# A change to a kernel

A Trainium2 kernel in Tile. Each change is traced through the code before it is run; then its result is given, and at the end why.

## The inputs

From the reference program:

~~~python
D_MODEL = 1024
BATCH = 1
SEQ = 512
DEPTH = 2
N_META = 16
CHUNK = 64
META_PAD = CHUNK - N_META
CONV_K = 4
D_FF = 2816
LRU_WIDTH = D_MODEL // 4
LRU_HEADS = 4
LRU_BLOCK = LRU_WIDTH // LRU_HEADS
LRU_C = 8.0
SSD_HEADS = 8
SSD_HEADDIM = 64
SSD_INNER = SSD_HEADS * SSD_HEADDIM
SSD_GROUPS = 2
SSD_HPG = SSD_HEADS // SSD_GROUPS
SSD_STATE = 64
SSD_CONV_DIM = SSD_INNER + 2 * SSD_GROUPS * SSD_STATE
DN_HEADS = 4
DN_DK = 64
DN_DV = 64
DN_CONV_DIM = DN_HEADS * (2 * DN_DK + DN_DV)
MIX_WIDTH = LRU_WIDTH + SSD_INNER + DN_HEADS * DN_DV
IN_SIZES = (LRU_WIDTH, LRU_WIDTH,
            SSD_INNER, SSD_CONV_DIM, SSD_HEADS,
            DN_CONV_DIM, DN_HEADS * DN_DV, DN_HEADS, DN_HEADS)
D_IN = sum(IN_SIZES)
IN_OFFSETS = [int(s) for s in np.cumsum(IN_SIZES)[:-1]]
DEEPNORM_ALPHA = (2 * DEPTH) ** 0.25
DEEPNORM_BETA = (8 * DEPTH) ** -0.25
FFN_RES = 0.5
LN_EPS = 1e-5
RMS_EPS = 1e-6
kernel_name = 'hymba_deepnorm_lru_ssd_deltanet_macaron'
F32 = jnp.float32
~~~

The reference program's inputs, by name, type and shape:

~~~text
x: float32 [1, 512, 1024]
meta: float32 [16, 1024]
ln_g: float32 [2, 3, 1024]
ln_b: float32 [2, 3, 1024]
ffn_w_gate: float32 [2, 2, 1024, 2816]
ffn_w_up: float32 [2, 2, 1024, 2816]
ffn_w_down: float32 [2, 2, 2816, 1024]
w_in: float32 [2, 1024, 2832]
lru_conv_w: float32 [2, 4, 256]
lru_conv_b: float32 [2, 256]
lru_w_a: float32 [2, 4, 64, 64]
lru_b_a: float32 [2, 256]
lru_w_x: float32 [2, 4, 64, 64]
lru_b_x: float32 [2, 256]
lru_lambda: float32 [2, 256]
ssd_conv_w: float32 [2, 4, 768]
ssd_conv_b: float32 [2, 768]
ssd_dt_bias: float32 [2, 8]
ssd_a_log: float32 [2, 8]
ssd_d: float32 [2, 8]
ssd_norm_w: float32 [2, 512]
dn_conv_w: float32 [2, 4, 768]
dn_a_log: float32 [2, 4]
dn_dt_bias: float32 [2, 4]
dn_norm_w: float32 [2, 64]
w_out: float32 [2, 1024, 1024]
~~~

## The kernel

This version passes the check below. Parts that the changes do not touch are left out, as marked.

~~~python
from contextlib import ExitStack
import concourse.bass as bass
import concourse.tile as tile
from concourse import mybir
from concourse._compat import with_exitstack
from concourse.masks import make_identity
F32 = mybir.dt.float32
F32R = mybir.dt.float32r
I32 = mybir.dt.int32
AF = mybir.ActivationFunctionType
ALU = mybir.AluOpType
AX = mybir.AxisListType
P = 128
D = 1024
KD = 8
FF = 2816
NF = 22
META = 16
NTOK = (272, 256)
ALPHA = 4.0 ** 0.25
C_FFN = 0.25 / ALPHA
C_MIX = 1.0 / ALPHA
LN_EPS = 1e-5 / (ALPHA * ALPHA)
RMS_EPS = 1e-6
HID_BUFS = 11
GROUPS = (3, 3, 3, 3, 3, 3, 2, 2)
ROW_LN_G, ROW_LN_B = 0, 48
ROW_LCW, ROW_LCB, ROW_LBA, ROW_LBX, ROW_LAM = 96, 112, 116, 120, 124
ROW_SCW, ROW_SCB, ROW_SNW, ROW_DCW, ROW_DNW = 128, 176, 188, 196, 244
NROW = 246
class Trunk:
    def __init__(self, ctx, tc, ins, out):
        self.ctx, self.tc, self.nc = ctx, tc, tc.nc
        self.ins, self.out = ins, out
        pool = lambda name, bufs, **kw: ctx.enter_context(tc.tile_pool(name=name, bufs=bufs, **kw))
        self.cp = pool("cp", 1)
        self.wr = pool("wr", 3)
        self.wh = pool("wh", 6)
        self.hp = pool("hp", 1)
        self.hid = pool("hid", HID_BUFS)
        self.wk = pool("wk", 2)
        self.mx = pool("mx", 1)
        self.ap = pool("ap", 2)
        self.dr = pool("dr", 1, space=bass.MemoryType.DRAM)
        self.psg = pool("psg", 3, space=bass.MemoryType.PSUM)
        self.psd = pool("psd", 2, space=bass.MemoryType.PSUM)
# ... lines 47 to 49 left out
    def tl(self, pool, shape, tag, dt=F32, **kw):
        self.n_alloc += 1
        return pool.tile(list(shape), dt, tag=tag, name=f"{tag}_{self.n_alloc}", **kw)
    def consts(self):
        nc, ins = self.nc, self.ins
        self.ident = self.tl(self.cp, [P, P], "ident")
        make_identity(nc, self.ident)
        self.onesd = self.tl(self.cp, [P, P], "onesd")
        nc.vector.memset(self.onesd, 1.0 / D)
        self.hh = [self.tl(self.hp, [P, KD, n], f"hh{u}", F32R) for u, n in enumerate(NTOK)]
        self.hl = [self.tl(self.hp, [P, KD, n], f"hl{u}", F32R) for u, n in enumerate(NTOK)]
        self.acc = [None, None]
        self.res = [self.tl(self.dr, [P, KD, n], f"res{u}") for u, n in enumerate(NTOK)]
        self.par = self.tl(self.cp, [P, NROW], "par")
        self.ones = self.tl(self.cp, [P, P], "ones")
        nc.gpsimd.memset(self.ones, 1.0)
        self.tri = self.tl(self.cp, [P, P], "tri")
        nc.gpsimd.affine_select(self.tri, self.ones, pattern=[[1, P]], compare_op=ALU.is_ge, fill=0.0, base=0, channel_multiplier=-1)
        self.bd = self.block_ones(64, "bd")
        self.bdtri = self.tl(self.cp, [P, P], "bdtri")
        nc.gpsimd.tensor_tensor(self.bdtri, self.tri, self.bd, ALU.mult)
        self.tri2 = self.tl(self.cp, [P, 64], "tri2")
        nc.gpsimd.tensor_tensor(self.tri2, self.bdtri[:, 0:64], self.bdtri[:, 64:128], ALU.add)
        self.eye2 = self.tl(self.cp, [P, 64], "eye2")
        nc.gpsimd.tensor_tensor(self.eye2, self.ident[:, 0:64], self.ident[:, 64:128], ALU.add)
        self.mask = []
        for k in (1, 2, 4, 8, 16, 32):
            m = self.block_ones(2 * k, f"mask{k}")
            v = m.rearrange("p (b c) -> p b c", c=2 * k)
            nc.gpsimd.memset(v[:, :, :k], 0.0)
            nc.gpsimd.affine_select(m, m, pattern=[[2 * k, P // (2 * k)], [0, 2 * k]], compare_op=ALU.is_ge, fill=0.0, base=k - 1, channel_multiplier=-1)
            self.mask.append(m)
        self.pm = self.tl(self.cp, [P, 1], "pm")
        nc.vector.tensor_reduce(self.pm, self.eye2[:, 0:META], axis=AX.X, op=ALU.add)
        self.halo = self.tl(self.cp, [P, 14, 3], "halo")
        self.lcar = self.tl(self.cp, [P, 2], "lcar")
    def block_ones(self, c, tag):
        nc = self.nc
        t = self.tl(self.cp, [P, P], tag)
        pat = [[-c, P // c], [0, c]]
        nc.gpsimd.affine_select(t, self.ones, pattern=pat, compare_op=ALU.is_ge, fill=0.0, base=0, channel_multiplier=1)
        pat = [[c, P // c], [0, c]]
        nc.gpsimd.affine_select(t, t, pattern=pat, compare_op=ALU.is_ge, fill=0.0, base=c - 1, channel_multiplier=-1)
        return t
    def load_params(self):
        nc, ins = self.nc, self.ins
# ... lines 96 to 109 left out
        for r0, src in rows:
# ... lines 111 to 128 left out
        def row(nm, n):
            t = self.tl(self.cp, [P, n], nm)
            nc.gpsimd.dma_start(t, ins[nm].rearrange("l h -> (l h)").partition_broadcast(P))
            return t
# ... lines 133 to 136 left out
        def halves(nm, n):
            r = row(nm, 2 * n)
            t = self.tl(self.cp, [P, n], nm + "_h")
            for h in range(2):
                nc.vector.tensor_copy(t[64 * h:64 * h + 64], r[64 * h:64 * h + 64].rearrange("p (n h) -> p n h", h=2)[:, :, h])
            return t
# ... lines 143 to 147 left out
    def load_gates(self, l):
        nc, ins = self.nc, self.ins
        self.wgate = self.tl(self.cp, [P, 2, 2, P], "wgate")
        nc.gpsimd.memset(self.wgate, 0.0)
        for gi, nm in enumerate(("lru_w_a", "lru_w_x")):
            for h in range(2):
                src = ins[nm][l].rearrange("(k h) i o -> h i k o", h=2)[h]
                nc.gpsimd.dma_start(self.wgate[64 * h:64 * h + 64, gi, :, 64 * h:64 * h + 64], src)
# ... lines 156 to 191 left out
    def new_acc(self, u):
        self.acc[u] = self.tl(self.ap, [P, KD, 272], "acc")[:, :, :NTOK[u]]
    def slab(self, src, ncol=P):
        nc = self.nc
        raw = self.tl(self.wr, [P, KD, P], "wr")
        srcs = src if isinstance(src, list) else [(0, src)]
        for c0, s in srcs:
            nc.sync.dma_start(raw[:, :, c0:c0 + s.shape[2]], s)
        hi = self.tl(self.wh, [P, KD, P], "wh", F32R)
        lo = self.tl(self.wh, [P, KD, P], "wl", F32R)
        nc.scalar.copy(hi[:, :, :ncol], raw[:, :, :ncol])
        nc.vector.tensor_tensor(lo[:, :, :ncol], raw[:, :, :ncol], hi[:, :, :ncol].bitcast(F32), ALU.subtract)
        return hi, lo
    def gemm(self, out, terms):
        mm = []
        for wh, wl, xh, xl in terms:
            mm.append((wh, xh))
        for wh, wl, xh, xl in terms:
            mm.append((wl, xh))
            mm.append((wh, xl))
        for i, (w, x) in enumerate(mm):
            self.nc.tensor.matmul(out, w, x, start=(i == 0), stop=(i == len(mm) - 1))
    def split(self, hi, lo, src):
        self.nc.scalar.copy(hi, src)
        self.nc.vector.tensor_tensor(lo, src, hi.bitcast(F32), ALU.subtract)
    def ffn(self, l, j, off=(0, 0)):
        nc, ins = self.nc, self.ins
        wg, wu, wd = ins["ffn_w_gate"][l, j], ins["ffn_w_up"][l, j], ins["ffn_w_down"][l, j]
        N = [n - o for n, o in zip(NTOK, off)]
        X = [[(self.hh[u][:, k, off[u]:], self.hl[u][:, k, off[u]:]) for k in range(KD)] for u in range(2)]
        slabs = {}
        def col_slab(w, nm, f):
            if (nm, f) not in slabs:
                slabs[nm, f] = self.slab(w[:, f * P:f * P + P].rearrange("(k p) c -> p k c", p=P))
            return slabs[nm, f]
        hidden = {}
        def gate_up(f, u):
# ... lines 229 to 242 left out
            hidden[f, u] = h
        def down(fs, u, first):
            n = N[u]
            for m in range(KD):
# ... lines 247 to 264 left out
        for g, ng in enumerate(GROUPS):
# ... lines 266 to 280 left out
            else:
                for u in range(2):
# ... lines 283 to 285 left out
                    yield u
    def rsqrt(self, y, v, tmp):
        nc = self.nc
        nc.vector.tensor_scalar(y.bitcast(I32), v.bitcast(I32), 1, None, ALU.logical_shift_right)
        nc.vector.tensor_scalar(y.bitcast(I32), y.bitcast(I32), -1, 0x5F3759DF, ALU.mult, ALU.add)
        for _ in range(3):
            nc.vector.tensor_tensor(tmp, y, y, ALU.mult)
            nc.vector.scalar_tensor_tensor(tmp, tmp, -0.5, v, ALU.mult, ALU.mult)
            nc.vector.scalar_tensor_tensor(y, tmp, 1.5, y, ALU.add, ALU.mult)
    def layer_norm(self, u, row, off=0, final=False, keep=False):
# ... lines 296 to 314 left out
        blocks = []
# ... lines 316 to 320 left out
        nb = len(blocks)
# ... lines 322 to 339 left out
        for m in range(KD):
            nc.vector.scalar_tensor_tensor(a[m], a[m], g[m], rp, ALU.mult, ALU.mult)
            if final:
                nc.scalar.activation(a[m], a[m], AF.Identity, bias=b[m])
                continue
            hi = self.hh[u][:, m, off:]
            nc.scalar.activation(hi, a[m], AF.Identity, bias=b[m])
            nc.vector.scalar_tensor_tensor(self.hl[u][:, m, off:], a[m], b[m], hi.bitcast(F32), ALU.add, ALU.subtract)
        if keep:
            for m in range(KD):
                nc.gpsimd.tensor_tensor(a[m], self.hh[u][:, m].bitcast(F32), self.hl[u][:, m].bitcast(F32), ALU.add)
            nc.sync.dma_start(self.res[u], self.acc[u])
    def col(self, r):
        return self.par[:, r:r + 1]
    def project(self, l, u, cols):
        w = self.ins["w_in"][l]
        srcs, c = [], 0
        for c0, n in cols:
            srcs.append((c, w[:, c0:c0 + n].rearrange("(k p) c -> p k c", p=P)))
            c += n
        hi, lo = self.slab(srcs, ncol=c)
        ps = self.tl(self.psg, [P, 512], "g")[:c, :NTOK[u]]
        self.gemm(ps, [(hi[:, k, :c], lo[:, k, :c], self.hh[u][:, k], self.hl[u][:, k]) for k in range(KD)])
        return ps
    def conv(self, u, idx, ps, wrow, kt, brow=None, dst=None):
        nc = self.nc
        n = NTOK[u]
        raw = self.tl(self.wk, [P, 3 + 272], "fh")
        if u == 0:
            nc.gpsimd.memset(raw[:, 0:3], 0.0)
        else:
            nc.gpsimd.tensor_copy(raw[:, 0:3], self.halo[:, idx])
        nc.scalar.copy(raw[:, 3:3 + n], ps)
        cv = self.tl(self.wk, [P, 272], "fs")[:, :n] if dst is None else dst
        nc.scalar.activation(cv, ps, AF.Identity, scale=self.col(wrow + 3 * kt), bias=0.0 if brow is None else self.col(brow))
        for j in (2, 1, 0):
            nc.vector.scalar_tensor_tensor(cv, raw[:, j:j + n], self.col(wrow + j * kt), cv, ALU.mult, ALU.add)
        if u == 0:
            nc.gpsimd.tensor_copy(self.halo[:, idx], raw[:, n:n + 3])
        return cv
    def silu2(self, x, n, dst=None, tag=None):
        nc = self.nc
        t = self.tl(self.wk, [P, 272], "ft")[:, :n]
        nc.scalar.activation(t, x, AF.Tanh)
        return t
    def small_times(self, l, u):
        nc = self.nc
        n = NTOK[u]
        ps = self.project(l, u, [(1792, 8), (2824, 8)])
        sm = self.tl(self.mx, [16, 272], "sm")
        nc.scalar.copy(sm[:, :n], ps)
        return sm
    def blocks(self, u):
        return [(0, META), (META, P), (META + P, P)] if u == 0 else [(0, P), (P, P)]
    def dn_project(self, l, u):
        nc = self.nc
        n = NTOK[u]
        kqs, vs = [], []
        for bi, (o, w) in enumerate(self.blocks(u)):
# ... lines 399 to 421 left out
    def dn_times(self, l, u, sm):
        nc = self.nc
        nc_ = 5 if u == 0 else 4
        T = lambda nm, **kw: self.tl(self.mx, [P, 5, 2], "dt_" + nm, **kw)[:, :nc_]
        ps = self.tl(self.psd, [P, 512], "d")
# ... lines 427 to 450 left out
        nc.vector.tensor_tensor(xa, xa, bc(self.d_dtb), ALU.add)
        g = T("g", bufs=2)
        self.softplus(g, xa, [P, nc_, 2])
        nc.vector.tensor_tensor(g, g, bc(self.d_a), ALU.mult)
        if u == 0:
            nc.vector.tensor_scalar(g[:, 0], g[:, 0], self.pm, None, ALU.mult)
        ps = self.tl(self.psd, [P, 512], "d")
        w2 = nc_ * 2
        pg = ps[:, :w2].rearrange("p (c j) -> p c j", j=2)
        pt = ps[:, 64:64 + w2].rearrange("p (c j) -> p c j", j=2)
        nc.tensor.matmul(pg, self.bdtri, g, start=True, stop=True)
        nc.tensor.matmul(pt, self.bd, g, start=True, stop=True)
        gcs, ne, dend, etot = T("gcs", bufs=2), T("ne", bufs=2), T("dend", bufs=2), T("etot", bufs=2)
        nc.vector.tensor_copy(gcs, pg)
        nc.scalar.activation(ne, pg, AF.Exp)
        nc.vector.tensor_scalar(ne, ne, -1.0, None, ALU.mult)
        nc.vector.tensor_tensor(dend, pt, gcs, ALU.subtract)
        nc.vector.tensor_scalar(dend, dend, 0.0, None, ALU.min)
        nc.scalar.activation(dend, dend, AF.Exp)
        nc.scalar.activation(etot, pt, AF.Exp)
        return dict(beta=beta, g=g, gcs=gcs, ne=ne, dend=dend, etot=etot)
    def dn_block(self, l, u, bi, kq, v, tm, ot, sq):
        nc = self.nc
        o, w = self.blocks(u)[bi]
        nch = 1 if w < P else 2
        cu = bi if (u == 0 and bi == 0) else (2 * bi - 1 if u == 0 else 2 * bi)
        units = [(p, c) for p in range(2) for c in range(nch)]
        t4 = lambda a: a[:, cu:cu + nch].rearrange("p c j -> p j c")
        H2 = lambda: self.tl(self.hid, [P, 2, 2, P], "hid")
        S1 = lambda tag, bufs: self.tl(self.mx, [P, 2, 2, 64], tag, bufs=bufs)
        gl = H2()
        pg = self.tl(self.psd, [P, 512], "d")[:, :256].rearrange("p (j c t) -> p j c t", j=2, c=2)
        for p, c in units:
            nc.vector.tensor_scalar(gl[:, p, c], self.bd, tm["g"][:, cu + c, p:p + 1], None, ALU.mult)
            nc.tensor.matmul(pg[:, p, c], gl[:, p, c], self.tri2, start=True, stop=True)
        kbd = H2()
        nc.gpsimd.memset(kbd, 0.0)
        for h in range(2):
            r = slice(64 * h, 64 * h + 64)
            nc.gpsimd.tensor_copy(kbd[r, :, :nch, 64 * h:64 * h + 64], kq[r, :, :nch, 0])
        em = S1("d_e", 2)
        eg = S1("d_eg", 1)
        V = lambda a: a[:, :, :nch]
        bc = lambda a: t4(a).unsqueeze(3).to_broadcast([P, 2, nch, 64])
        nc.vector.tensor_tensor(V(em), V(pg), bc(tm["gcs"]), ALU.subtract)
        nc.vector.tensor_scalar(V(em), V(em), 0.0, None, ALU.min)
        nc.scalar.activation(V(em), V(em), AF.Exp)
        nc.scalar.activation(V(eg), V(pg), AF.Exp)
        tri = self.tri2.unsqueeze(1).to_broadcast([P, 2, 64])
        for p in range(2):
            nc.gpsimd.tensor_tensor(em[:, p, :nch], em[:, p, :nch], tri[:, :nch], ALU.mult)
        qd = S1("d_qd", 2)
        nc.gpsimd.tensor_tensor(V(qd), kq[:, :, :nch, 1], V(eg), ALU.mult)
        pk = self.tl(self.psd, [P, 512], "d").rearrange("p (j c s t) -> p j c s t", j=2, c=2, s=2)
        for p, c in units:
            nc.tensor.matmul(pk[:, p, c], kbd[:, p, c], kq[:, p, c].rearrange("p s t -> p (s t)"), start=True, stop=True)
        at = S1("d_at", 2)
        nc.vector.tensor_tensor(V(at), pk[:, :, :nch, 1], V(em), ALU.mult)
        ss = self.tl(self.mx, [P, 4, 2, 2], "d_ss", bufs=2)
        dg = S1("d_eg", 1)
        eye = self.eye2.unsqueeze(1).to_broadcast([P, nch, 64])
        for p in range(2):
            nc.vector.tensor_tensor(dg[:, p, :nch], pk[:, p, :nch, 0], eye, ALU.mult)
        s0, cb, irk, tmp = (ss[:, i, :, :nch] for i in range(4))
        nc.vector.tensor_reduce(s0, V(dg), axis=AX.X, op=ALU.add)
        nc.vector.tensor_scalar(s0, s0, RMS_EPS, None, ALU.add)
        nc.vector.reciprocal(cb, s0)
        nc.vector.tensor_tensor(cb, cb, t4(tm["beta"]), ALU.mult)
        self.rsqrt(irk, s0, tmp)
        nc.vector.tensor_tensor(irk, irk, s0, ALU.mult)
        eb = S1("d_eg", 1)
        nc.vector.tensor_tensor(V(eb), V(em), cb.unsqueeze(3).to_broadcast([P, 2, nch, 64]), ALU.mult)
        nn = H2()
        nc.gpsimd.memset(nn, 0.0)
        for h in range(2):
            r = slice(64 * h, 64 * h + 64)
            nc.vector.tensor_tensor(nn[r, :, :nch, 64 * h:64 * h + 64], pk[r, :, :nch, 0], eb[r, :, :nch], ALU.mult)
        kd = H2()
        px = self.tl(self.psd, [P, 512], "d").rearrange("p (j c t) -> p j c t", j=2, c=2)
        for p, c in units:
            nc.tensor.transpose(px[:, p, c], kbd[:, p, c], self.ident)
        bc2 = lambda a: a.unsqueeze(3).to_broadcast([P, 2, nch, P])
        nc.vector.tensor_tensor(V(kd), V(px), bc2(t4(tm["dend"])), ALU.mult)
        vt = S1("d_vt", 2)
        px = self.tl(self.psd, [P, 512], "d")[:, :256].rearrange("p (j c t) -> p j c t", j=2, c=2)
        for p, c in units:
            for h in range(2):
                r = slice(64 * h, 64 * h + 64)
                nc.tensor.matmul(px[r, p, c], v[r, p, c], self.ident[r, r], start=True, stop=True)
        nc.vector.tensor_tensor(V(vt), V(px), irk.unsqueeze(3).to_broadcast([P, 2, nch, 64]), ALU.mult)
        def masked(m):
            t = H2()
            for p in range(2):
                nc.gpsimd.tensor_tensor(t[:, p, :nch], nn[:, p, :nch], m.unsqueeze(1).to_broadcast([P, nch, P]), ALU.mult)
            return t
        eye4 = self.ident.unsqueeze(1).to_broadcast([P, nch, P])
        x = y = None
        for lv in range(6):
            cm = masked(self.mask[lv])
            pw = self.tl(self.psd, [P, 512], "d").rearrange("p (j c t) -> p j c t", j=2, c=2)
            for p, c in units:
                nc.tensor.matmul(pw[:, p, c], cm[:, p, c], self.ident if x is None else x[:, p, c], start=True, stop=True)
            if lv < 2:
                wm = H2()
            for p in range(2):
                nc.vector.tensor_tensor(wm[:, p, :nch], eye4, pw[:, p, :nch], ALU.subtract)
            if x is None:
                x = wm
                y = H2()
                for p in range(2):
                    nc.gpsimd.tensor_tensor(y[:, p, :nch], eye4, cm[:, p, :nch], ALU.subtract)
                continue
            if lv < 5:
                px = self.tl(self.psd, [P, 512], "d").rearrange("p (j c t) -> p j c t", j=2, c=2)
                for p, c in units:
                    nc.tensor.matmul(px[:, p, c], y[:, p, c], wm[:, p, c], start=True, stop=True)
                nc.scalar.copy(V(x), V(px))
            py = self.tl(self.psd, [P, 512], "d").rearrange("p (j c t) -> p j c t", j=2, c=2)
            for p, c in units:
                nc.tensor.matmul(py[:, p, c], wm[:, p, c], y[:, p, c], start=True, stop=True)
            nc.scalar.copy(V(y), V(py))
        for c in range(nch):
            t0 = 0 if w < P else 64 * c
            tn = META if w < P else 64
            for p in range(2):
                tc_ = lambda a: a[:, cu + c, p:p + 1]
                s_old = self.dstate[p]
                ps = self.tl(self.psd, [P, 512], "d")
                r = self.tl(self.mx, [P, 64], "d_r", bufs=2)
                if s_old is None:
                    rr = vt[:, p, c]
                else:
                    nc.tensor.matmul(ps[:, 0:64], kbd[:, p, c], s_old, start=True, stop=True)
                    nc.vector.scalar_tensor_tensor(r, ps[:, 0:64], tc_(tm["ne"]), vt[:, p, c], ALU.mult, ALU.add)
                    rr = r
                nc.tensor.matmul(ps[:, 64:128], y[:, p, c], rr, start=True, stop=True)
                wv = self.tl(self.mx, [P, 64], "d_w", bufs=2)
                nc.vector.tensor_scalar(wv, ps[:, 64:128], cb[:, p, c:c + 1], None, ALU.mult)
                nc.tensor.matmul(ps[:, 128:192], kd[:, p, c], wv, start=True, stop=True)
                s_new = self.tl(self.mx, [P, 64], f"d_s{p}", bufs=3)
                if s_old is None:
                    nc.vector.tensor_copy(s_new, ps[:, 128:192])
                else:
                    nc.vector.scalar_tensor_tensor(s_new, s_old, tc_(tm["etot"]), ps[:, 128:192], ALU.mult, ALU.add)
                self.dstate[p] = s_new
                for h in range(2):
                    rs = slice(64 * h, 64 * h + 64)
                    po = ps[rs, 192:192 + tn]
                    if s_old is not None:
                        nc.tensor.matmul(po, s_old[rs], qd[rs, p, c, :tn], start=True, stop=False)
                    nc.tensor.matmul(po, wv[rs], at[rs, p, c, :tn], start=s_old is None, stop=True)
                nc.scalar.copy(ot[p][:, o + t0:o + t0 + tn], ps[:, 192:192 + tn])
        qq = S1("d_eg", 1)
        nc.scalar.activation(V(qq), kq[:, :, :nch, 1], AF.Square)
        pq = self.tl(self.psd, [P, 512], "d")
        for p in range(2):
            lh = qq[:, p, 0, :w] if w < P else qq[:, p].rearrange("p c t -> p (c t)")
            nc.tensor.matmul(pq[:w, 2 * p:2 * p + 2], lh, self.bd[:, 0:128:64], start=True, stop=True)
        nc.vector.tensor_copy(sq[:w, bi, 0], pq[:w, 0:4])
    def bcast_rows(self, u, sel):
        ps = self.tl(self.psm, [P, 512], "m")[:, :NTOK[u]]
        for bi, (o, w) in enumerate(self.blocks(u)):
            cols = sel(bi, w)
            m = P // len(cols)
            for i, c in enumerate(cols):
                self.nc.tensor.matmul(ps[m * i:m * i + m, o:o + w], c.to_broadcast([w, m]), self.ident[:w, :w], start=True, stop=True)
        return ps
    def out_split(self, u, k, o):
        n = NTOK[u]
        self.split(self.hh[u][:, k], self.hl[u][:, k], o)
    def dn_finish(self, l, u, ot, sq, gates):
        nc = self.nc
        n = NTOK[u]
        nb = len(self.blocks(u))
        po = self.tl(self.psm, [P, 512], "m")
        for p in range(2):
            q = self.tl(self.wk, [P, 272], "lq")[:, :n]
            nc.scalar.activation(q, ot[p], AF.Square)
            for bi, (o, w) in enumerate(self.blocks(u)):
                nc.tensor.matmul(po[:w, bi * 4 + 2 * p:bi * 4 + 2 * p + 2], q[:, o:o + w], self.bd[:, 0:128:64], start=True, stop=True)
        for bi, (o, w) in enumerate(self.blocks(u)):
            nc.vector.tensor_copy(sq[:w, bi, 1], po[:w, bi * 4:bi * 4 + 4])
        T = lambda i: sq[:, :nb, i]
        rq, a2, tmp = T(2), T(3), T(4)
# ... lines 635 to 647 left out
    def silu_gate(self, l, u, c0, tag):
        nc = self.nc
        n = NTOK[u]
        ps = self.project(l, u, [(c0, P)])
        t = self.tl(self.wk, [P, 272], "ft")[:, :n]
        nc.scalar.activation(t, ps, AF.Tanh, scale=0.5)
        g = self.tl(self.wk, [P, 272], tag)[:, :n]
        nc.vector.scalar_tensor_tensor(g, t, 1.0, ps, ALU.add, ALU.mult)
        return g
    def ssd_project(self, l, u, big):
        nc = self.nc
        n = NTOK[u]
        res = []
        for i, t in enumerate((4, 5, 0, 1, 2, 3)):
            ps = self.project(l, u, [(1024 + t * P, P)])
            cv = self.conv(u, t, ps, ROW_SCW + l * 24 + t, 6, ROW_SCB + l * 6 + t)
            th = self.silu2(cv, n)
            d = big[:, i, :n]
            nc.vector.scalar_tensor_tensor(d, th, 1.0, cv, ALU.add, ALU.mult)
            res.append(d)
        return res[2:], res[0], res[1]
    def ssd_times(self, l, u, sm):
        nc = self.nc
        bl = self.blocks(u)
        nb = len(bl)
        T = lambda nm, j=8, **kw: self.tl(self.mx, [P, 3, j], "st_" + nm, **kw)[:, :nb]
        ps = self.tl(self.pss, [P, 512], "s")
        x = T("x")
        nc.vector.memset(x, 0.0)
        for bi, (o, w) in enumerate(bl):
            nc.tensor.transpose(ps[:w, bi * 16:bi * 16 + 16], sm[:, o:o + w], self.ident[:16, :16])
        for bi, (o, w) in enumerate(bl):
            nc.vector.tensor_copy(x[:w, bi], ps[:w, bi * 16:bi * 16 + 8])
        bc = lambda a: a[:, 8 * l:8 * l + 8].unsqueeze(1).to_broadcast([P, nb, 8])
        nc.vector.tensor_tensor(x, x, bc(self.s_dtb), ALU.add)
        dt = T("dt", bufs=2)
        self.softplus(dt, x, [P, nb, 8])
        adt = T("adt", bufs=2)
        nc.vector.tensor_tensor(adt, dt, bc(self.s_a), ALU.mult)
        ps = self.tl(self.pss, [P, 512], "s")
        pc = ps[:, :nb * 8].rearrange("p (b h) -> p b h", h=8)
        pt = ps[:, 64:64 + nb * 8].rearrange("p (b h) -> p b h", h=8)
        nc.tensor.matmul(pc, self.tri, adt, start=True, stop=True)
        for bi, (o, w) in enumerate(bl):
            nc.tensor.matmul(pt[:, bi], self.ones[:w], adt[:w, bi], start=True, stop=True)
        cs, dtd, tot = T("cs", bufs=2), T("dtd", bufs=2), T("tot", 4, bufs=2)
        nc.vector.tensor_copy(cs, pc)
        nc.vector.tensor_tensor(dtd, pt, cs, ALU.subtract)
        nc.vector.tensor_scalar(dtd, dtd, 0.0, None, ALU.min)
        nc.scalar.activation(dtd, dtd, AF.Exp)
        nc.vector.tensor_tensor(dtd, dtd, dt, ALU.mult)
        for g in range(2):
            r = slice(64 * g, 64 * g + 64)
            nc.scalar.activation(tot[r], pt[r, :, 4 * g:4 * g + 4], AF.Exp)
        return dict(dt=dt, adt=adt, cs=cs, dtd=dtd, tot=tot)
    def ssd_block(self, l, u, bi, xs, B, C, tm):
        nc = self.nc
        o, w = self.blocks(u)[bi]
        last = u == 1 and bi == 1
        S2 = lambda tag, bufs: self.tl(self.mx, [P, 512], tag, bufs=bufs)
        px = self.tl(self.pss, [P, 512], "s")
        for j in range(4):
            nc.tensor.transpose(px[:w, j * P:j * P + P], xs[j][:, o:o + w], self.ident)
        xt, xd = S2("s_xt", 1), S2("s_xd", 1)
        hv = lambda a: a[:w].rearrange("p (h c) -> p h c", h=8)
        bc = lambda a: a[:w, bi].unsqueeze(2).to_broadcast([w, 8, 64])
        nc.vector.tensor_tensor(hv(xt), hv(px), bc(tm["dt"]), ALU.mult)
        if not last:
            nc.vector.tensor_tensor(hv(xd), hv(px), bc(tm["dtd"]), ALU.mult)
        pb = self.tl(self.pss, [P, 512], "s")
        if not last:
            nc.tensor.transpose(pb[:w, 0:P], B[:, o:o + w], self.ident)
        pb2 = [pb, self.tl(self.pss, [P, 512], "s")]
        for g in range(2):
            r = slice(64 * g, 64 * g + 64)
            nc.tensor.matmul(pb2[g][:w, P:P + w], B[r, o:o + w], C[r, o:o + w], start=True, stop=True)
        bt = self.tl(self.mx, [P, P], "s_bt", bufs=1)
        if not last:
            nc.scalar.copy(bt[:w], pb[:w, 0:P])
        sm_ = self.tl(self.mx, [P, 2, P], "s_sm", bufs=1)
        for g in range(2):
            nc.vector.tensor_tensor(sm_[:w, g, :w], pb2[g][:w, P:P + w], self.tri[:w, :w], ALU.mult)
        M = []
        ce = S2("s_ce", 1).rearrange("p (h t) -> p h t", h=4)
        for g in range(2):
            pg = self.tl(self.pss, [P, 512], "s").rearrange("p (h t) -> p h t", h=4)
            for h in range(4):
                lh = tm["adt"][:w, bi, 4 * g + h:4 * g + h + 1].to_broadcast([w, P])
                nc.tensor.matmul(pg[:, h, :w], lh, self.tri[:w, :w], start=True, stop=True)
            m = S2("s_m", 2).rearrange("p (h t) -> p h t", h=4)
            for h in range(4):
                nc.vector.tensor_scalar(m[:w, h, :w], pg[:w, h, :w], tm["cs"][:w, bi, 4 * g + h:4 * g + h + 1], 0.0, ALU.subtract, ALU.min)
            r = slice(64 * g, 64 * g + 64)
            if self.sstate is not None:
                nc.scalar.activation(ce[r, :, :w], pg[r, :, :w], AF.Exp)
            nc.scalar.activation(m[:w, :, :w], m[:w, :, :w], AF.Exp)
            nc.gpsimd.tensor_tensor(m[:w, :, :w], m[:w, :, :w], sm_[:w, g, :w].unsqueeze(1).to_broadcast([w, 4, w]), ALU.mult)
            M.append(m)
        if self.sstate is not None:
            nc.vector.tensor_tensor(ce[:, :, :w], ce[:, :, :w], C[:, o:o + w].unsqueeze(1).to_broadcast([P, 4, w]), ALU.mult)
        py2 = [self.tl(self.pss, [P, 512], "s").rearrange("p (j t) -> p j t", j=4) for _ in range(2)]
        for h in range(8):
            g, hh = divmod(h, 4)
            r = slice(64 * g, 64 * g + 64)
            dst = py2[g][64 * (h % 2):64 * (h % 2) + 64, hh // 2, :w]
            st = self.sstate
            if st is not None:
                nc.tensor.matmul(dst, st[r, hh * 64:hh * 64 + 64], ce[r, hh, :w], start=True, stop=False)
            nc.tensor.matmul(dst, xt[:w, h * 64:h * 64 + 64], M[g][:w, hh, :w], start=st is None, stop=True)
        for j in range(4):
            v = xs[j][:, o:o + w]
# ... lines 759 to 773 left out
    def ssd_finish(self, l, u, xs):
# ... lines 775 to 777 left out
        nb = len(bl)
        po = self.tl(self.psm, [P, 512], "m")
        for g in range(2):
            q = []
            for j in (2 * g, 2 * g + 1):
                t = self.tl(self.wk, [P, 272], "lq")[:, :n]
                nc.scalar.activation(t, xs[j], AF.Square)
                q.append(t)
            nc.gpsimd.tensor_tensor(q[0], q[0], q[1], ALU.add)
            for bi, (o, w) in enumerate(bl):
                nc.tensor.matmul(po[:w, bi * 2 + g:bi * 2 + g + 1], q[0][:, o:o + w], self.ones[:, 0:1], start=True, stop=True)
        sv = self.tl(self.mx, [P, 3, 3, 2], "s_sv", bufs=2)
        v, y, tmp = (sv[:, i, :nb] for i in range(3))
        nc.vector.memset(v, 1.0)
        for bi, (o, w) in enumerate(bl):
            nc.vector.tensor_scalar(v[:w, bi], po[:w, bi * 2:bi * 2 + 2], 0.25 / 256, RMS_EPS, ALU.mult, ALU.add)
        self.rsqrt(y, v, tmp)
        for g in range(2):
            rb = self.bcast_rows(u, lambda bi, w: [sv[:w, 1, bi, g:g + 1]])
            for j in (2 * g, 2 * g + 1):
                nc.vector.scalar_tensor_tensor(xs[j], xs[j], self.col(ROW_SNW + 4 * l + j), rb, ALU.mult, ALU.mult)
                self.out_split(u, 2 + j, xs[j])
    def lru(self, l, u):
        nc = self.nc
        n = NTOK[u]
        L = lambda tag: self.tl(self.wk if tag[0] == "l" and tag[1] != "_" else self.mx, [P, 272], tag)[:, :n]
        hs = []
        for k in range(2):
            ps = self.project(l, u, [(k * P, P)])
            uc = L("l_u")
            self.conv(u, 6 + k, ps, ROW_LCW + l * 8 + k, 2, ROW_LCB + l * 2 + k, dst=uc)
            gt = []
            for gi, row in ((0, ROW_LBA), (1, ROW_LBX)):
                pg = self.tl(self.psm, [P, 512], "m")[:, :n]
                nc.tensor.matmul(pg, self.wgate[:, gi, k], uc, start=True, stop=True)
                e = L(("ls", "ls2")[gi])
                nc.vector.tensor_scalar(e, pg, self.col(row + 2 * l + k), -87.0, ALU.add, ALU.max)
                nc.scalar.activation(e, e, AF.Exp, scale=-1.0)
                nc.vector.tensor_scalar(e, e, 1.0, None, ALU.add)
                nc.vector.reciprocal(e, e)
                gt.append(e)
            r, i = gt
            nc.gpsimd.tensor_tensor(i, i, uc, ALU.mult)
            c8 = self.c8[:, 2 * l + k:2 * l + k + 1]
            a, th = L("lq"), L("l_t")
            nc.scalar.activation(a, r, AF.Exp, scale=c8)
            nc.scalar.activation(th, r, AF.Tanh, scale=c8)
            nc.gpsimd.tensor_tensor(r, a, a, ALU.mult)
            nc.vector.scalar_tensor_tensor(r, r, 1.0, th, ALU.add, ALU.mult)
            nc.vector.tensor_scalar(r, r, -1.0, 1e-37, ALU.mult, ALU.max)
            self.rsqrt(th, r, uc)
            nc.gpsimd.tensor_tensor(r, r, th, ALU.mult)
            nc.gpsimd.tensor_tensor(i, i, r, ALU.mult)
            h = self.tl(self.mx, [P, 272], "l_h", bufs=4)[:, :n]
            nc.vector.tensor_tensor_scan(h, a, i, 0.0 if u == 0 else self.lcar[:, k:k + 1], ALU.mult, ALU.add)
            if u == 0:
                nc.gpsimd.tensor_copy(self.lcar[:, k:k + 1], h[:, n - 1:n])
            hs.append(h)
        return hs
    def lru_finish(self, l, u, hs):
        nc = self.nc
# ... lines 839 to 849 left out
    def mixer(self, l):
# ... lines 851 to 855 left out
        for u in range(2):
            n = NTOK[u]
            sm = self.small_times(l, u)
            kqs, vs = self.dn_project(l, u)
            tm = self.dn_times(l, u, sm)
            big = self.tl(self.ap, [P, KD, 272], "acc")
            ot = [big[:, 6 + p, :n] for p in range(2)]
            sq = self.tl(self.mx, [P, 3, 5, 4], "d_sq", bufs=2)
            nc.vector.memset(sq, 1.0)
            for bi in range(len(self.blocks(u))):
                self.dn_block(l, u, bi, kqs[bi], vs[bi], tm, ot, sq)
            xs, B, C = self.ssd_project(l, u, big)
            ts = self.ssd_times(l, u, sm)
            for bi in range(len(self.blocks(u))):
                self.ssd_block(l, u, bi, xs, B, C, ts)
            hs = self.lru(l, u)
            st.append((ot, sq, xs, hs))
        for u in range(2):
            ot, sq, xs, hs = st[u]
            self.lru_finish(l, u, hs)
            gates = [self.silu_gate(l, u, 2568 + p * P, "fh") for p in range(2)]
            for j in range(4):
                z = self.silu_gate(l, u, 512 + j * P, "fs")
                nc.gpsimd.tensor_tensor(xs[j], xs[j], z, ALU.mult)
            for k in range(2):
                self.out_split(u, k, hs[k])
            self.dn_finish(l, u, ot, sq, gates)
            self.ssd_finish(l, u, xs)
    def mix_out(self, l, u, off=0):
        nc = self.nc
        n = NTOK[u] - off
        w = self.ins["w_out"][l]
        self.new_acc(u)
        nc.sync.dma_start(self.acc[u], self.res[u])
        for m in range(KD):
            hi, lo = self.slab(w[:, m * P:m * P + P].rearrange("(k p) c -> p k c", p=P))
            ps = self.tl(self.psg, [P, 512], "g")[:, :n]
            self.gemm(ps, [(hi[:, k], lo[:, k], self.hh[u][:, k, off:], self.hl[u][:, k, off:]) for k in range(KD)])
            a = self.acc[u][:, m, off:]
            nc.vector.scalar_tensor_tensor(a, ps, C_MIX, a, ALU.mult, ALU.add)
    def store(self, u):
        nc = self.nc
        off = META if u == 0 else 0
        for b in range(2):
            o = self.tl(self.wr, [P, KD, P], "wr")
            for q in range(2):
                ps = self.tl(self.pss, [P, 512], "s")
                for k in range(4):
                    nc.tensor.transpose(ps[:, k * P:k * P + P], self.acc[u][:, q * 4 + k, off + b * P:off + b * P + P], self.ident)
                nc.vector.tensor_copy(o[:, q * 4:q * 4 + 4, :], ps.rearrange("p (k c) -> p k c", k=4))
            r0 = u * 256 + b * P
            nc.sync.dma_start(self.out[0, r0:r0 + P, :], o.rearrange("p k c -> p (k c)"))
# ... lines 908 to 948 left out
_INS = ['x', 'meta', 'ln_g', 'ln_b', 'ffn_w_gate', 'ffn_w_up', 'ffn_w_down', 'w_in',
# ... lines 950 to 952 left out
def kernel(**inputs):
# ... lines 954 to 960 left out
    for name in _INS:
        a = _np.ascontiguousarray(inputs[name])
        arrays[f"in_{name}_dram"] = a
        ins[name] = nc.dram_tensor(f"in_{name}_dram", a.shape, _mybir.dt.from_np(a.dtype), kind="ExternalInput").ap()
    out = nc.dram_tensor("out_0_dram", (1, 512, D), _mybir.dt.float32, kind="ExternalOutput").ap()
# ... lines 966 to 970 left out
~~~

## The check

Each version is built for the chip and then run in the instruction-level simulator with its race detector on. The run must end, and the outputs must be finite and agree with the reference within bounds. A version can fail by a data race, a semaphore race, a deadlock, NaN or inf, wrong values, a read of memory that it has not written, or a refusal by the build. The simulator fills memory that was never written with NaN and refuses most reads of bytes that still belong to an earlier tile. Tile gives a tile its slot at its first write; tiles of one tag take their slots in the order in which the code first writes them, while other ready work may be reordered; a deadlock over slots is found when the kernel is built.

## Change 1, to the kernel above

~~~diff
--- before.py
+++ after.py
@@ -22,7 +22,7 @@
 C_MIX = 1.0 / ALPHA
 LN_EPS = 1e-5 / (ALPHA * ALPHA)
 RMS_EPS = 1e-6
-HID_BUFS = 11
+HID_BUFS = 10
 GROUPS = (3, 3, 3, 3, 3, 3, 2, 2)
 ROW_LN_G, ROW_LN_B = 0, 48
 ROW_LCW, ROW_LCB, ROW_LBA, ROW_LBX, ROW_LAM = 96, 112, 116, 120, 124
@@ -73,7 +73,8 @@
         self.eye2 = self.tl(self.cp, [P, 64], "eye2")
         nc.gpsimd.tensor_tensor(self.eye2, self.ident[:, 0:64], self.ident[:, 64:128], ALU.add)
         self.mask = []
-        for k in (1, 2, 4, 8, 16, 32):
+        self.bd16 = self.block_ones(16, "bd16")
+        for k in (16, 32):
             m = self.block_ones(2 * k, f"mask{k}")
             v = m.rearrange("p (b c) -> p b c", c=2 * k)
             nc.gpsimd.memset(v[:, :, :k], 0.0)
@@ -361,7 +362,7 @@
         ps = self.tl(self.psg, [P, 512], "g")[:c, :NTOK[u]]
         self.gemm(ps, [(hi[:, k, :c], lo[:, k, :c], self.hh[u][:, k], self.hl[u][:, k]) for k in range(KD)])
         return ps
-    def conv(self, u, idx, ps, wrow, kt, brow=None, dst=None):
+    def conv(self, u, idx, ps, wrow, kt, brow=None):
         nc = self.nc
         n = NTOK[u]
         raw = self.tl(self.wk, [P, 3 + 272], "fh")
@@ -370,7 +371,7 @@
         else:
             nc.gpsimd.tensor_copy(raw[:, 0:3], self.halo[:, idx])
         nc.scalar.copy(raw[:, 3:3 + n], ps)
-        cv = self.tl(self.wk, [P, 272], "fs")[:, :n] if dst is None else dst
+        cv = self.tl(self.wk, [P, 272], "fs")[:, :n]
         nc.scalar.activation(cv, ps, AF.Identity, scale=self.col(wrow + 3 * kt), bias=0.0 if brow is None else self.col(brow))
         for j in (2, 1, 0):
             nc.vector.scalar_tensor_tensor(cv, raw[:, j:j + n], self.col(wrow + j * kt), cv, ALU.mult, ALU.add)
@@ -469,12 +470,14 @@
         nc.scalar.activation(dend, dend, AF.Exp)
         nc.scalar.activation(etot, pt, AF.Exp)
         return dict(beta=beta, g=g, gcs=gcs, ne=ne, dend=dend, etot=etot)
-    def dn_block(self, l, u, bi, kq, v, tm, ot, sq):
-        nc = self.nc
+    def dn_units(self, u, bi):
         o, w = self.blocks(u)[bi]
         nch = 1 if w < P else 2
         cu = bi if (u == 0 and bi == 0) else (2 * bi - 1 if u == 0 else 2 * bi)
-        units = [(p, c) for p in range(2) for c in range(nch)]
+        return o, w, nch, cu, [(p, c) for p in range(2) for c in range(nch)], 16 * cu
+    def dn_pre(self, u, bi, kq, tm, sq):
+        nc = self.nc
+        o, w, nch, cu, units, q0 = self.dn_units(u, bi)
         t4 = lambda a: a[:, cu:cu + nch].rearrange("p c j -> p j c")
         H2 = lambda: self.tl(self.hid, [P, 2, 2, P], "hid")
         S1 = lambda tag, bufs: self.tl(self.mx, [P, 2, 2, 64], tag, bufs=bufs)
@@ -488,7 +491,7 @@
         for h in range(2):
             r = slice(64 * h, 64 * h + 64)
             nc.gpsimd.tensor_copy(kbd[r, :, :nch, 64 * h:64 * h + 64], kq[r, :, :nch, 0])
-        em = S1("d_e", 2)
+        em = S1("d_e", 1)
         eg = S1("d_eg", 1)
         V = lambda a: a[:, :, :nch]
         bc = lambda a: t4(a).unsqueeze(3).to_broadcast([P, 2, nch, 64])
@@ -499,14 +502,14 @@
         tri = self.tri2.unsqueeze(1).to_broadcast([P, 2, 64])
         for p in range(2):
             nc.gpsimd.tensor_tensor(em[:, p, :nch], em[:, p, :nch], tri[:, :nch], ALU.mult)
-        qd = S1("d_qd", 2)
+        qd = S1("d_qd", 3)
         nc.gpsimd.tensor_tensor(V(qd), kq[:, :, :nch, 1], V(eg), ALU.mult)
         pk = self.tl(self.psd, [P, 512], "d").rearrange("p (j c s t) -> p j c s t", j=2, c=2, s=2)
         for p, c in units:
             nc.tensor.matmul(pk[:, p, c], kbd[:, p, c], kq[:, p, c].rearrange("p s t -> p (s t)"), start=True, stop=True)
-        at = S1("d_at", 2)
+        at = S1("d_at", 3)
         nc.vector.tensor_tensor(V(at), pk[:, :, :nch, 1], V(em), ALU.mult)
-        ss = self.tl(self.mx, [P, 4, 2, 2], "d_ss", bufs=2)
+        ss = self.tl(self.mx, [P, 4, 2, 2], "d_ss", bufs=4)
         dg = S1("d_eg", 1)
         eye = self.eye2.unsqueeze(1).to_broadcast([P, nch, 64])
         for p in range(2):
@@ -516,51 +519,97 @@
         nc.vector.tensor_scalar(s0, s0, RMS_EPS, None, ALU.add)
         nc.vector.reciprocal(cb, s0)
         nc.vector.tensor_tensor(cb, cb, t4(tm["beta"]), ALU.mult)
+        nc.vector.tensor_scalar(tmp, cb, -1.0, None, ALU.mult)
+        eb = S1("d_eg", 1)
+        nc.vector.tensor_tensor(V(eb), V(em), tmp.unsqueeze(3).to_broadcast([P, 2, nch, 64]), ALU.mult)
+        nn = S1("d_n", 4)
+        nc.vector.tensor_tensor(V(nn), pk[:, :, :nch, 0], V(eb), ALU.mult)
         self.rsqrt(irk, s0, tmp)
         nc.vector.tensor_tensor(irk, irk, s0, ALU.mult)
-        eb = S1("d_eg", 1)
-        nc.vector.tensor_tensor(V(eb), V(em), cb.unsqueeze(3).to_broadcast([P, 2, nch, 64]), ALU.mult)
-        nn = H2()
-        nc.gpsimd.memset(nn, 0.0)
+        qq = S1("d_eg", 1)
+        nc.scalar.activation(V(qq), kq[:, :, :nch, 1], AF.Square)
+        pq = self.tl(self.psd, [P, 512], "d")
+        for p in range(2):
+            lh = qq[:, p, 0, :w] if w < P else qq[:, p].rearrange("p c t -> p (c t)")
+            nc.tensor.matmul(pq[:w, 2 * p:2 * p + 2], lh, self.bd[:, 0:128:64], start=True, stop=True)
+        nc.vector.tensor_copy(sq[:w, bi, 0], pq[:w, 0:4])
+        dn = self.tl(self.dr, [2, 16448], "d_nd", bufs=2)
         for h in range(2):
-            r = slice(64 * h, 64 * h + 64)
-            nc.vector.tensor_tensor(nn[r, :, :nch, 64 * h:64 * h + 64], pk[r, :, :nch, 0], eb[r, :, :nch], ALU.mult)
+            dst = dn[h, :16384].rearrange("(a j c t) -> a j c t", j=2, c=2, t=64)
+            nc.sync.dma_start(dst[:, :, :nch], nn[64 * h:64 * h + 64, :, :nch])
+        src = dn.rearrange("h (b x) -> (h b) x", b=4)[:, :4096].rearrange("q (j y t) -> q j y t", y=4, t=64)[:, :, :, :16]
+        for k, (p, c) in enumerate(units):
+            nc.sync.dma_start(self.dgat[q0 + 8 * k:q0 + 8 * k + 8].rearrange("q (j i) -> q j i", i=16), src[:, :, 2 * p + c])
+        return dict(kbd=kbd, qd=qd, at=at, nn=nn, cb=cb, irk=irk)
+    def dn_solve(self, u):
+        nc = self.nc
+        nq = 80 if u == 0 else 64
+        g = self.dgat[:nq].rearrange("q (j i) -> q j i", i=16)
+        xy = self.tl(self.hid, [P, 2, 16, 16], "hid")
+        y = xy[:nq, 1]
+        nc.gpsimd.memset(y, 0.0)
+        nc.gpsimd.memset(xy[:nq, 1].rearrange("q j i -> q (j i)")[:, 0:256:17], 1.0)
+        t = self.tl(self.mx, [P, 256], "d_eg", bufs=1)
+        for i in range(1, 16):
+            v = t[:nq, :i * i].rearrange("q (r j) -> q r j", j=i)
+            nc.vector.tensor_tensor(v, y[:, :i, :i], g[:, :i, i].unsqueeze(1).to_broadcast([nq, i, i]), ALU.mult)
+            nc.vector.tensor_reduce(y[:, :i, i:i + 1], v, axis=AX.X, op=ALU.add)
+        nc.vector.tensor_copy(xy[:nq, 0].rearrange("q i j -> q j i"), y)
+        dx = self.tl(self.dr, [2, 80, 256], "d_xd", bufs=2)
+        nc.sync.dma_start(dx[:, :nq].rearrange("x q f -> q x f"), xy[:nq].rearrange("q x j i -> q x (j i)"))
+        return dx
+    def dn_post(self, u, bi, v, tm, ot, pre, dx):
+        nc = self.nc
+        o, w, nch, cu, units, q0 = self.dn_units(u, bi)
+        t4 = lambda a: a[:, cu:cu + nch].rearrange("p c j -> p j c")
+        H2 = lambda: self.tl(self.hid, [P, 2, 2, P], "hid")
+        V = lambda a: a[:, :, :nch]
+        kbd, qd, at, nn, cb, irk = (pre[k] for k in ("kbd", "qd", "at", "nn", "cb", "irk"))
+        tx = self.tl(self.mx, [P, 2, 4, 16], "d_tx", bufs=2)
+        nu = len(units)
+        for k in range(2):
+            src = dx[k, q0:q0 + 8 * nu].rearrange("(y q) (j i) -> (q j) y i", q=8, i=16)
+            nc.sync.dma_start(tx[:, k, :nu], src)
+        xy = []
+        bd16 = self.bd16.rearrange("p (b i) -> p b i", i=16)
+        for k in range(2):
+            t = H2()
+            for p in range(2):
+                e = nc.gpsimd if k else nc.vector
+                e.tensor_tensor(
+                    t[:, p, :nch].rearrange("p c (b i) -> p c b i", i=16),
+                    tx[:, k, p * nch:p * nch + nch].unsqueeze(2).to_broadcast([P, nch, 8, 16]),
+                    bd16.unsqueeze(1).to_broadcast([P, nch, 8, 16]), ALU.mult)
+            xy.append(t)
+        x, y = xy
         kd = H2()
         px = self.tl(self.psd, [P, 512], "d").rearrange("p (j c t) -> p j c t", j=2, c=2)
         for p, c in units:
             nc.tensor.transpose(px[:, p, c], kbd[:, p, c], self.ident)
         bc2 = lambda a: a.unsqueeze(3).to_broadcast([P, 2, nch, P])
         nc.vector.tensor_tensor(V(kd), V(px), bc2(t4(tm["dend"])), ALU.mult)
-        vt = S1("d_vt", 2)
+        vt = self.tl(self.mx, [P, 2, 2, 64], "d_vt", bufs=2)
         px = self.tl(self.psd, [P, 512], "d")[:, :256].rearrange("p (j c t) -> p j c t", j=2, c=2)
         for p, c in units:
             for h in range(2):
                 r = slice(64 * h, 64 * h + 64)
                 nc.tensor.matmul(px[r, p, c], v[r, p, c], self.ident[r, r], start=True, stop=True)
         nc.vector.tensor_tensor(V(vt), V(px), irk.unsqueeze(3).to_broadcast([P, 2, nch, 64]), ALU.mult)
-        def masked(m):
-            t = H2()
+        eye4 = self.ident.unsqueeze(1).to_broadcast([P, nch, P])
+        wm = H2()
+        for lv in range(2):
+            cm = H2()
             for p in range(2):
-                nc.gpsimd.tensor_tensor(t[:, p, :nch], nn[:, p, :nch], m.unsqueeze(1).to_broadcast([P, nch, P]), ALU.mult)
-            return t
-        eye4 = self.ident.unsqueeze(1).to_broadcast([P, nch, P])
-        x = y = None
-        for lv in range(6):
-            cm = masked(self.mask[lv])
+                nc.gpsimd.tensor_tensor(
+                    cm[:, p, :nch].rearrange("p c (h t) -> p c h t", h=2),
+                    nn[:, p, :nch].unsqueeze(2).to_broadcast([P, nch, 2, 64]),
+                    self.mask[lv].rearrange("p (h t) -> p h t", h=2).unsqueeze(1).to_broadcast([P, nch, 2, 64]), ALU.mult)
             pw = self.tl(self.psd, [P, 512], "d").rearrange("p (j c t) -> p j c t", j=2, c=2)
             for p, c in units:
-                nc.tensor.matmul(pw[:, p, c], cm[:, p, c], self.ident if x is None else x[:, p, c], start=True, stop=True)
-            if lv < 2:
-                wm = H2()
+                nc.tensor.matmul(pw[:, p, c], cm[:, p, c], x[:, p, c], start=True, stop=True)
             for p in range(2):
-                nc.vector.tensor_tensor(wm[:, p, :nch], eye4, pw[:, p, :nch], ALU.subtract)
-            if x is None:
-                x = wm
-                y = H2()
-                for p in range(2):
-                    nc.gpsimd.tensor_tensor(y[:, p, :nch], eye4, cm[:, p, :nch], ALU.subtract)
-                continue
-            if lv < 5:
+                nc.vector.tensor_tensor(wm[:, p, :nch], eye4, pw[:, p, :nch], ALU.add)
+            if lv == 0:
                 px = self.tl(self.psd, [P, 512], "d").rearrange("p (j c t) -> p j c t", j=2, c=2)
                 for p, c in units:
                     nc.tensor.matmul(px[:, p, c], y[:, p, c], wm[:, p, c], start=True, stop=True)
@@ -600,13 +649,6 @@
                         nc.tensor.matmul(po, s_old[rs], qd[rs, p, c, :tn], start=True, stop=False)
                     nc.tensor.matmul(po, wv[rs], at[rs, p, c, :tn], start=s_old is None, stop=True)
                 nc.scalar.copy(ot[p][:, o + t0:o + t0 + tn], ps[:, 192:192 + tn])
-        qq = S1("d_eg", 1)
-        nc.scalar.activation(V(qq), kq[:, :, :nch, 1], AF.Square)
-        pq = self.tl(self.psd, [P, 512], "d")
-        for p in range(2):
-            lh = qq[:, p, 0, :w] if w < P else qq[:, p].rearrange("p c t -> p (c t)")
-            nc.tensor.matmul(pq[:w, 2 * p:2 * p + 2], lh, self.bd[:, 0:128:64], start=True, stop=True)
-        nc.vector.tensor_copy(sq[:w, bi, 0], pq[:w, 0:4])
     def bcast_rows(self, u, sel):
         ps = self.tl(self.psm, [P, 512], "m")[:, :NTOK[u]]
         for bi, (o, w) in enumerate(self.blocks(u)):
@@ -708,7 +750,7 @@
         px = self.tl(self.pss, [P, 512], "s")
         for j in range(4):
             nc.tensor.transpose(px[:w, j * P:j * P + P], xs[j][:, o:o + w], self.ident)
-        xt, xd = S2("s_xt", 1), S2("s_xd", 1)
+        xt, xd = S2("s_2", 5), S2("s_2", 5)
         hv = lambda a: a[:w].rearrange("p (h c) -> p h c", h=8)
         bc = lambda a: a[:w, bi].unsqueeze(2).to_broadcast([w, 8, 64])
         nc.vector.tensor_tensor(hv(xt), hv(px), bc(tm["dt"]), ALU.mult)
@@ -728,13 +770,13 @@
         for g in range(2):
             nc.vector.tensor_tensor(sm_[:w, g, :w], pb2[g][:w, P:P + w], self.tri[:w, :w], ALU.mult)
         M = []
-        ce = S2("s_ce", 1).rearrange("p (h t) -> p h t", h=4)
+        ce = S2("s_2", 5).rearrange("p (h t) -> p h t", h=4)
         for g in range(2):
             pg = self.tl(self.pss, [P, 512], "s").rearrange("p (h t) -> p h t", h=4)
             for h in range(4):
                 lh = tm["adt"][:w, bi, 4 * g + h:4 * g + h + 1].to_broadcast([w, P])
                 nc.tensor.matmul(pg[:, h, :w], lh, self.tri[:w, :w], start=True, stop=True)
-            m = S2("s_m", 2).rearrange("p (h t) -> p h t", h=4)
+            m = S2("s_2", 5).rearrange("p (h t) -> p h t", h=4)
             for h in range(4):
                 nc.vector.tensor_scalar(m[:w, h, :w], pg[:w, h, :w], tm["cs"][:w, bi, 4 * g + h:4 * g + h + 1], 0.0, ALU.subtract, ALU.min)
             r = slice(64 * g, 64 * g + 64)
@@ -800,12 +842,11 @@
     def lru(self, l, u):
         nc = self.nc
         n = NTOK[u]
-        L = lambda tag: self.tl(self.wk if tag[0] == "l" and tag[1] != "_" else self.mx, [P, 272], tag)[:, :n]
+        L = lambda tag: self.tl(self.wk, [P, 272], tag)[:, :n]
         hs = []
         for k in range(2):
             ps = self.project(l, u, [(k * P, P)])
-            uc = L("l_u")
-            self.conv(u, 6 + k, ps, ROW_LCW + l * 8 + k, 2, ROW_LCB + l * 2 + k, dst=uc)
+            uc = self.conv(u, 6 + k, ps, ROW_LCW + l * 8 + k, 2, ROW_LCB + l * 2 + k)
             gt = []
             for gi, row in ((0, ROW_LBA), (1, ROW_LBX)):
                 pg = self.tl(self.psm, [P, 512], "m")[:, :n]
@@ -819,7 +860,7 @@
             r, i = gt
             nc.gpsimd.tensor_tensor(i, i, uc, ALU.mult)
             c8 = self.c8[:, 2 * l + k:2 * l + k + 1]
-            a, th = L("lq"), L("l_t")
+            a, th = L("lq"), L("ft")
             nc.scalar.activation(a, r, AF.Exp, scale=c8)
             nc.scalar.activation(th, r, AF.Tanh, scale=c8)
             nc.gpsimd.tensor_tensor(r, a, a, ALU.mult)
@@ -862,8 +903,12 @@
             ot = [big[:, 6 + p, :n] for p in range(2)]
             sq = self.tl(self.mx, [P, 3, 5, 4], "d_sq", bufs=2)
             nc.vector.memset(sq, 1.0)
-            for bi in range(len(self.blocks(u))):
-                self.dn_block(l, u, bi, kqs[bi], vs[bi], tm, ot, sq)
+            self.dgat = self.tl(self.mx, [P, 256], "d_eg", bufs=1)
+            nb = len(self.blocks(u))
+            pre = [self.dn_pre(u, bi, kqs[bi], tm, sq) for bi in range(nb)]
+            dx = self.dn_solve(u)
+            for bi in range(nb):
+                self.dn_post(u, bi, vs[bi], tm, ot, pre[bi], dx)
             xs, B, C = self.ssd_project(l, u, big)
             ts = self.ssd_times(l, u, sm)
             for bi in range(len(self.blocks(u))):
~~~

### Trace

1. The diff, hunk by hunk.
 - `HID_BUFS` goes from 11 to 10; each `H2` tile is [P,2,2,P] fp32, 2048 B per partition, and a `hid` slot has the size of the tag's largest tile, the feed-forward's [P,2,272], 2176 B.
 - Masks shrink from six to two (16, 32), and `bd16` is added.
 - `conv` loses `dst`; `cv` is always a `wk` tile, tag `fs`.
 - `dn_block` splits into `dn_units`, `dn_pre`, `dn_solve` and `dn_post`.
 - Slots: `d_e` 2→1, `d_qd` and `d_at` 2→3, `d_ss` 2→4; `d_n` with 4 is new.
 - New DRAM tiles `d_nd` and `d_xd`, and an SBUF tile `d_tx` with 2 slots.
 - `qq`/`pq` move into `dn_pre`. The solve's scratch `t` is in `mx` under `d_eg`, bufs 1.
 - The SSD tags `s_xt`, `s_xd`, `s_ce`, `s_m` merge into `s_2` with 5.
 - `lru` drops `l_u` and `l_t`, using `fs` and `ft`.
 - `mixer` creates `self.dgat` in `mx` under `d_eg`, bufs 1, then runs all `dn_pre`, one `dn_solve`, all `dn_post`.

2. Space. `hid` −2176 B, masks −4·512 + 512 = −1536 B, `d_e` −1024, `d_qd` and `d_at` +2048, `d_ss` +128, `d_n` +4096, `d_tx` +1024, `l_u` and `l_t` −2·1088. The net is about +384 B per partition. `s_2` is 5·2048 B, the same as 1+1+1+2 slots before. Growth is small and the total cannot be formed, since lines are left out; nothing points to a refusal.

3. Gather addresses. Is the diagonal extraction right? `dn` is [2,16448]; `rearrange("h (b x) -> (h b) x", b=4)` gives x = 4112 = 16·256 + 16. Row b therefore starts at a = 16b, t = 16b within `(a j c t)`, whose a-step is 256. `[:, :4096]` splits into j = 16, y = 4, t = 64, cut to 16. That is the 16×16 diagonal block, and `src[:, :, 2 * p + c]` picks the unit. For u = 0, block 0 has cu = 0, q0 = 0, two units, rows 0–15; block 1 has q0 = 16, rows 16–47; block 2 has cu = 3, q0 = 48, rows 48–79. That fills `nq = 80`. For u = 1, q0 is 0 and 32, giving 64. With nch = 1 only c = 0 is written and only c = 0 is read. The addresses close.

4. The solve's arithmetic. `nn` carries the sign through `tmp = -cb`, so `eye4` plus the product replaces the former subtraction. `y` starts as the identity by the step-17 memset; column i sums y[:i,:i]·g[:i,i]. Row 0 at i = 1 gives g[0,1], as (I − N)⁻¹ requires. The values are consistent.

5. Who owns the `d_eg` slot? All of its users: in `dn_pre`, `eg = S1("d_eg", 1)`, then `dg`, `eb`, `qq`; in `mixer`, `self.dgat = self.tl(self.mx, [P, 256], "d_eg", bufs=1)`; in `dn_solve`, `t = self.tl(self.mx, [P, 256], "d_eg", bufs=1)`. `S1` also takes from `self.mx`. Same pool, same tag, one slot of 1024 B.

 The `tile()` call for `dgat` comes before any `dn_pre`, but the slot is given at first write. That write is `nc.sync.dma_start(self.dgat[q0 + 8 * k:q0 + 8 * k + 8]...)` near the end of `dn_pre`. So for u = 0, bi = 0 the order is eg, dg, eb, qq, dgat. Does the first block run? `eg` is last read by `qd`; `dg` by the reduce to `s0`; `eb` by `nn`; `qq` by the `pq` matmuls. Each is dead before the next needs the slot, and then `dgat` takes it. No stop so far.

6. Second trip, u = 0, bi = 1. `nc.scalar.activation(V(eg), V(pg), AF.Exp)` is the first write of a new `d_eg` tile, so it needs the slot held by `dgat`. When is `dgat` released? After all its accessors. These include the block 1 DMAs into rows 16–47, the block 2 DMAs into rows 48–79, and `g[:, :i, i]` in `dn_solve` for i = 1 to 15.

 The block 1 DMAs read `src`, a view of `dn`, written from `nn[64 * h:64 * h + 64, :, :nch]`. `nn` is the product of `pk` and `eb`, and `eb` is itself a `d_eg` tile following `eg` and `dg` in that slot. So `eg` (block 1) waits for `dgat`, `dgat` waits for its block 1 DMA, and that DMA waits for `eb`, which waits behind `eg`. The cycle is closed.

7. Could reordering open it? Giving block 1's `eg` the slot before `dgat` would contradict the order of first writes in the code, fixed within a tag: the block 0 `dgat` DMA is written before block 1's `eg`. There is no second slot, as every call says 1. Closed against escape.

8. A second cycle, independent of the first. At i = 1 in `dn_solve`, the multiply writes `v`, a view of `t`, and reads `g`, a view of `dgat`. `t`'s first write needs the one slot, yet the same instruction reads `dgat`, and so do fourteen more after it. `dgat` cannot be released before an instruction that is waiting for its slot. This cycle would stand even with a single block per half.

9. Other tags. `d_qd` 3, `d_at` 3, `d_n` 4 and `d_ss` 4 cover u = 0's three blocks held in `pre`. `d_e` with 1 is last read by `eb`, before the next block's `em`. `hid`: three `kbd`, then `xy`, then x, y, kd, wm and two `cm` per block; 3 + 1 + 6 = 10 at most, and `xy` retires after its DMA out. That closes.

10. PSUM `d`, 2 slots: `pg` is read into `em` and `eg`, `pk` lives until `nn`, and `pq` comes after it. It closes. `s_2`: at most five tiles live per SSD block; the next `xt` takes any free slot or, if none is free, waits for one of them to be freed after its last use, and the printed lines show no use after the block. In `lru`, `uc` is a `fs` tile with 2 slots, still held when `rsqrt(th, r, uc)` uses it as scratch, and no other `fs` is written within that trip. It closes.

11. Weighing. The `d_eg` cycle of step 6 holds on every schedule, is met at u = 0, block 1 of the first layer, and is seen over slots at build time. Step 8 gives a second one. No data race, no wrong value and no operand fault was found ahead of it. The forecast is a deadlock over the single `d_eg` slot, found while the kernel is being built.

Verdict before the run: it deadlocks (chance of passing: 2 in 100).

### Result

The version deadlocked.

~~~text
DeadlockException: Deadlock detected!
Tile d_sq_2807_18677 (needed by I-18678, InstMemset from kernel.py::905) is waiting for a slot of tag 'd_sq' of pool 'mx' (bufs=2); all of that tag's slots are held by d_sq_1077_6776, d_sq_746_5178.
Tile s_sv_3402_21673 (needed by I-21674, InstMemset from kernel.py::833) is waiting for a slot of tag 's_sv' of pool 'mx' (bufs=2); all of that tag's slots are held by s_sv_1341_8174, s_sv_1402_8578.
Tile wgate_2733_18289 (needed by I-18290, InstMemset from kernel.py::152) is waiting for a slot of tag 'wgate' of pool 'cp' (bufs=1); all of that tag's slots are held by wgate_672_4790.
Tile d_v1_2740_18330 (needed by I-18332, InstMemset from kernel.py::405) is waiting for a slot of tag 'd_v1' of pool 'mx' (bufs=1); all of that tag's slots are held by d_v1_679_4831.
Tile d_eg_767_5257 (needed by I-5261, InstActivation from kernel.py::501) is waiting for a slot of tag 'd_eg' of pool 'mx' (bufs=1); all of that tag's slots are held by d_eg_747_5180.
Tile lv_2080_13470 (needed by I-13471, InstMemset from kernel.py::325) is waiting for a slot of tag 'lv' of pool 'wk' (bufs=2); all of that tag's slots are held by lv_1449_8910, lv_1495_9258.
Tile smd_1062_6720 (needed by I-6721, InstTensorCopy from kernel.py::439) is waiting for a slot of tag 'smd' of pool 'mx' (bufs=2); all of that tag's slots are held by smd_1060_6714, smd_1061_6717.
Tile st_x_2985_19499 (needed by I-19500, InstMemset from kernel.py::718) is waiting for a slot of tag 'st_x' of pool 'mx' (bufs=1); all of that tag's slots are held by st_x_1217_7459.
Tile fs_1193_7324 (needed by I-7325, InstActivation from kernel.py::375) is waiting for a slot of tag 'fs' of pool 'wk' (bufs=2); all of that tag's slots are held by fs_1179_7240, fs_1186_7282.
Tile fh_1206_7405 (needed by I-7406, InstTensorCopy from kernel.py::372) is waiting for a slot of tag 'fh' of pool 'wk' (bufs=2); all of that tag's slots are held by fh_1192_7321, fh_1199_7363.
[cut]
~~~

## Trying a fix

Steps 6 and 8 found it: `d_eg_767`, block 1's `eg`, waits on `d_eg_747`, which is `dgat`. The other lines printed before the cut name no edited gather. `dgat` needs a slot outside `d_eg`; `s_2` is idle until `ssd_block` and costs no space.

~~~diff
--- before.py
+++ after.py
@@ -904,5 +904,5 @@
             sq = self.tl(self.mx, [P, 3, 5, 4], "d_sq", bufs=2)
             nc.vector.memset(sq, 1.0)
-            self.dgat = self.tl(self.mx, [P, 256], "d_eg", bufs=1)
+            self.dgat = self.tl(self.mx, [P, 256], "s_2", bufs=5)
             nb = len(self.blocks(u))
             pre = [self.dn_pre(u, bi, kqs[bi], tm, sq) for bi in range(nb)]
~~~

`d_eg` then serves only short-lived tiles, including the solve's `t`, so both cycles vanish. `dgat` needs 1024 of a 2048-byte `s_2` slot; it dies in `dn_solve`, before the same half's five SSD tiles, and the second half's gather waits only for earlier SSD work. The space total stays as in the failing version. Risks are left-out SSD or feed-forward lines and a fault that the deadlock hid; the traced values look sound. Chance of passing: 85 in 100.

The patched version passed the check.

The run confirms that `dgat` under `s_2` ends the deadlock; the patched version was not run on a chip. It cures the fault for the check. The second half's gather shares slots with the first half's SSD work, so "idle until `ssd_block`" holds only before the first SSD block. "five SSD tiles" is the most one block writes; a half has two or three blocks. No other printed place had to change for the check to pass.

## Why change 1 failed

By the check's rule a slot is given at first write, in code order within a tag, and it is free again only after the tile's last use. A one-slot tag can therefore not hold a tile that stays live across blocks while each block writes tiles of that tag on which its later uses depend. Before the change `d_eg` held only `eg`, `dg`, `eb` and `qq`, each dead before the next was written, and no `dgat` existed.

On a chip. The build stops while the instructions are being ordered, so no program exists and nothing reaches a chip.

The trace in hindsight. The forecast was right, and step 6 decided it. Step 8's second cycle, `t` against `dgat` in `dn_solve`, is sound from the code but does not appear in the printed part of the message; as a cause of its own it was not run. The patched version does not have it, since `t` stays in `d_eg` while `dgat` sits in `s_2`. Step 9's list of `hid` tiles leaves out one `gl` per block. Each is last read by the `pg` matmuls of its own block, before the tiles of `dn_solve` and `dn_post` are written, so the close stands. Step 10's close for `s_2` rested partly on left-out lines of `ssd_block`, and step 2 formed no total. The patched version passes with the same five `s_2` slots, which now also hold `dgat`, and with the same total bytes, and so bears both out.

To carry over. When a change splits a per-block routine into passes and adds a tile that lives across all blocks, list every user of its tag in order of first write. Count the slots that long-lived tiles hold. Check that enough are left for every later user that must run before those tiles can be released; with one slot, none is left.
